# A change to a kernel

A Trainium2 kernel in Tile for eight cores. Each change is traced through the code before it is run; then its result is given, and at the end why.

## The inputs

From the reference program:

~~~python
D_MODEL = 1024
BATCH = 1
SEQ = 512
DEPTH = 2
CTX_LEN = 256
GRID_W = 64
N_DIR = 2
MIX_W = 512
N_BRANCH = 3
HG_HEADS = 4
HG_DK = 128
HG_DV = MIX_W // HG_HEADS
ML_HEADS = 4
ML_DV = MIX_W // ML_HEADS
ML_DQK = ML_DV // 2
LRU_W = MIX_W
LRU_BLOCKS = 8
LRU_BD = LRU_W // LRU_BLOCKS
LRU_C = 8.0
CONV_W = 4
CONV_LEFT = 2
FFN_HIDDEN = ((8 * D_MODEL // 3 + 255) // 256) * 256
CHUNK = 64
EPS = 1e-6
NEG_BIG = -1e30
LB_TINY = 1e-30
IN_SIZES = (
    HG_HEADS * HG_DK,
    HG_HEADS * HG_DV,
    HG_HEADS * HG_DV,
    N_DIR * HG_HEADS * HG_DK,
    ML_HEADS * ML_DQK,
    ML_HEADS * ML_DQK,
    ML_HEADS * ML_DV,
    ML_HEADS * ML_DV,
    N_DIR * ML_HEADS,
    N_DIR * ML_HEADS,
    LRU_W,
    LRU_W,
    N_BRANCH * D_MODEL,
)
N_IN = sum(IN_SIZES)
ML_FGATE_IDX = 9
N_MIX_PARTS = 12
kernel_name = 'hybrid_hgrn2_mlstm_rglru_dit_trunk'
~~~

The reference program's inputs, by name, type and shape, before any split over the cores:

~~~text
x: bfloat16 [1, 512, 1024]
c: bfloat16 [1, 1024]
ctx: bfloat16 [1, 256, 1024]
c_ctx: bfloat16 [1024]
w_ada: bfloat16 [2, 1024, 6144]
b_ada: bfloat16 [2, 6144]
ln1: bfloat16 [2, 1024]
w_in: bfloat16 [2, 1024, 8208]
b_in: bfloat16 [2, 8208]
hg_lb_raw: bfloat16 [2, 2, 512]
hg_norm: bfloat16 [2, 512]
ml_norm: bfloat16 [2, 512]
conv_w: bfloat16 [2, 4, 512]
conv_b: bfloat16 [2, 512]
lru_gate_w: bfloat16 [2, 2, 2, 8, 64, 64]
lru_gate_b: bfloat16 [2, 2, 2, 512]
lru_lambda: bfloat16 [2, 2, 512]
w_branch: bfloat16 [2, 3, 512, 1024]
w_out: bfloat16 [2, 1024, 1024]
ln2: bfloat16 [2, 1024]
w_ffn_in: bfloat16 [2, 1024, 5632]
w_ffn_out: bfloat16 [2, 2816, 1024]
final_norm: bfloat16 [1024]
~~~

## The kernel

This version passes the check below. Parts that the changes do not touch are left out, as marked.

~~~python
from concourse import mybir
import ml_dtypes
import numpy as np
import concourse.bass as bass
from concourse.kernels.custom_comms.mesh import tile_mesh_allgather_device, tile_mesh_alltoall_device
AF = mybir.ActivationFunctionType
ALU = mybir.AluOpType
BF = mybir.dt.bfloat16
F32 = mybir.dt.float32
F16 = mybir.dt.float16
G8 = [list(range(8))]
ALL = ("core_a", "core_b", "hbm")
HEAD = ("core_a", "core_b")
EPS = 1e-6
ET = mybir.EngineType
def input_shard_spec():
    return {
        "x": (None, ALL, None),
        "ctx": (None, ALL, None),
        "w_ada": (None, None, ALL),
        "b_ada": (None, ALL),
        "hg_lb_raw": (None, "hbm", HEAD),
# ... lines 23 to 29 left out
NL = 9
def _consts():
    P = 128
    t = np.arange(P)
    C = np.zeros((P, NL, P), np.float32)
# ... lines 35 to 46 left out
    M = np.zeros((P, 6, 32), np.float32)
# ... lines 48 to 81 left out
def kernel(tc, ins, outs):
    nc = tc.nc
    V, S, GP, PE = nc.vector, nc.scalar, nc.gpsimd, nc.tensor
# ... lines 85 to 91 left out
    def act(out, in_, f, **k):
        return S.activation(out, in_, f, **k)
    with tc.sbuf_pool(name="w", bufs=1) as wp, tc.sbuf_pool(name="a", bufs=1) as ap, tc.psum_pool(name="ps", bufs=6) as pp, tc.psum_pool(name="pg", bufs=2) as pgp, \
            tc.manual_schedule(engines={ET.Activation}):
        _n = [0]
        def ps(shape=(128, 512), dt=F32):
            _n[0] += 1
            return pp.tile(list(shape), dt, tag="ps", name=f"ps{_n[0]}")
        def pg():
            _n[0] += 1
            return pgp.tile([128, 512], F32, tag="pg", name=f"pg{_n[0]}")
        share = {"hv": "hv", "wada0": "hT", "wada1": "E", "xr": "hq", "recvG": "hT", "recvF": "QK", "sendF": "E", "hid0": "qd", "hid1": "sqt",
                 "gifa": "gz0", "nsq": "vT", "xg": "gz1", "XTg": "gz1", "up": "gz1", "lhi": "lhi", "llo": "llo", "kd": "mvT", "kdT": "lhi", "hm": "llo", "mgb": "mvT",
                 "msc": "lhT", "qi": "llT", "osq": "qd", "bT": "qpre", "oo": "E", "rs2": "xc", "mg": "gz0",
                 "h64": "hk", "bcum": "t0", "tv": "nf", "aa": "t1", "la": "t2", "dd": "gz0", "qe": "t1", "Z": "nf",
                 "y2": "t0", "hl": "sqt", "recvO0": "lf", "recvO1": "ii", "recvO2": "nf", "orow": "hq", "kw": "sm0"}
        def T(shape, dt, name, bufs=1):
            tag = share.get(name, name)
            return ap.tile(list(shape), dt, tag=tag, name=name, bufs=bufs)
        ds = nc.sync.dma_start
        das = nc.scalar.dma_start
        CW = NL * 128 + 192
# ... lines 114 to 116 left out
        cb = wp.tile([128, CW], BF, name="cb")
        cid = wp.tile([128, 384], BF, name="cid")
# ... lines 119 to 122 left out
        das(out=xr[0:64, :], in_=ins["x"][0])
        GP.dma_start(out=xr[64:96, :], in_=ins["ctx"][0])
        das(out=pr0[0:16, :], in_=ins["ln1"][:, :].rearrange("l (k p) -> (l k) p", p=128))
        das(out=pr0[16:28, :], in_=ins["b_ada"][:, :].rearrange("l (k p) -> (l k) p", p=128))
        ds(out=w[:], in_=ins["w_ada"][0].rearrange("(k p) n -> p k n", p=128))
        wada = [w]
        core = wp.tile([128, 268], F32, name="core")
# ... lines 130 to 139 left out
        id16 = wp.tile([128, 128], F16, name="id16")
        V.tensor_copy(id16[:], ident)
        id32 = wp.tile([64, 64], F32, name="id32")
        V.tensor_copy(id32[:], ident[0:64, 0:64])
        p_ = ps()
        PE.matmul(p_[:, 0:16], lhsT=prc[:], rhs=ident[0:16, 0:16], start=True, stop=True)
        ptc = wp.tile([128, 16], F32, name="ptc")
# ... lines 147 to 154 left out
        p_ = ps()
        PE.matmul(p_[:, 0:28], lhsT=pr0[:], rhs=ident[0:28, 0:28], start=True, stop=True)
        pt0 = wp.tile([128, 28], F32, name="pt0")
# ... lines 158 to 163 left out
        def rowload(q, t, name, n, src, cols=None):
            if name not in rows:
                rows[name] = (t, rr[t])
                rr[t] += n
            a = rows[name][1]
            pr = pr1 if t == 1 else pr2
            q(out=pr[a:a + n, :] if cols is None else pr[a:a + n, cols[0]:cols[1]], in_=src)
# ... lines 171 to 184 left out
        NW = 11
        WI = {nm: i for i, nm in enumerate(order)}
        def biasload(q, t, nm):
            of, bw, st = wcols[nm]
            for i in range(128 // bw):
                rowload(q, t, "b" + nm, 2, ins["b_in"][:, bass.ds(of + i * st, bw)], (i * bw, i * bw + bw))
# ... lines 191 to 197 left out
        for nm in ("f", "q", "x", "qk", "v", "i"):
            biasload(GP.dma_start, 1, nm)
        assert rr[1] <= 36
        def late_params(dep):
            rowload(ds, 2, "ln2", 16, ins["ln2"][:, :].rearrange("l (k p) -> (l k) p", p=128))
            rowload(ds, 2, "fin", 8, ins["final_norm"][:].rearrange("(k p) -> k p", p=128))
            rowload(ds, 2, "hgn", 2, ins["hg_norm"][:, bass.ds(g * 128, 128)])
            rowload(ds, 2, "mln", 2, ins["ml_norm"][:, bass.ds(g * 128, 128)])
            for nm in ("A0", "M0", "M1", "M2", "A1"):
                biasload(ds, 2, nm)
        big = wp.tile([128, 128], F32, name="big")
        def gate(t, dep):
            GP.tensor_copy(t, dep)
        def load_blocks(l, wt, dep, names):
            W = ins["w_in"][l]
            for nm in names:
                of, bw, st = wcols[nm]
                for i in range(128 // bw):
                    c0 = WI[nm] * 128 + i * bw
                    if dep is not None:
                        gate(wt[0:1, 0, c0:c0 + 1], dep)
                    ds(out=wt[:, :, c0:c0 + bw], in_=W[:, bass.ds(of + i * st, bw)].rearrange("(k p) n -> p k n", p=128))
        def load_win_rest(win, dep):
            load_blocks(0, win[0], dep, order[3:])
        wif_ = wp.tile([128, 8, 64], BF, name="wif")
        V.memset(wif_[:], 0.0)
        gw_ = wp.tile([128, 2, 128], BF, name="gw")
# ... lines 225 to 233 left out
        def load_win(l, dep=None):
            wt = wp.tile([128, 8, NW * 128], BF, tag="win", name=f"win{l}")
            wif, gw = wif_, gw_
            if dep is not None:
                gate(wif[0:1, 0, 0:1], dep)
                gate(wif[0:1, 0, 32:33], dep)
            W = ins["w_in"][l]
            ds(out=wif[:, :, 0:8], in_=W[:, 4096:4104].rearrange("(k p) n -> p k n", p=128))
            ds(out=wif[:, :, 32:40], in_=W[:, 4104:4112].rearrange("(k p) n -> p k n", p=128))
            load_blocks(l, wt, dep, order[0:3] if l == 0 else order)
            for z in range(2):
                for n in range(2):
                    ds(out=gw[64 * n:64 * n + 64, z, 64 * n:64 * n + 64], in_=ins["lru_gate_w"][l, 0, z, n])
            return wt, wif, gw
        def load_wb(l, dep):
            wb = wp.tile([128, 12, 1024], BF, tag="wb", name=f"wb{l}")
            for n in (2, 0, 1):
                gate(wb[0:1, 4 * n, 0:1], dep)
                ds(out=wb[:, 4 * n:4 * n + 4, :], in_=ins["w_branch"][l, n].rearrange("(k p) n -> p k n", p=128))
            return wb
        def load_wo(l, dep):
            wo = wp.tile([128, 8, 1024], BF, tag="wo", name=f"wo{l}")
            gate(wo[0:1, 0, 0:1], dep)
            ds(out=wo[:], in_=ins["w_out"][l].rearrange("(k p) n -> p k n", p=128))
            return wo
        def load_ffn(l, dep):
            wff = wp.tile([128, 8 * 704 + 3072], BF, tag="wf", name=f"wf{l}")
            wi = wff[:, 0:5632].rearrange("p (k n) -> p k n", k=8)
            W = ins["w_ffn_in"][l]
# ... lines 263 to 275 left out
        XT = wp.tile([128, 8, 96], F32, name="XT")
        for h2 in range(2):
# ... lines 278 to 283 left out
        def ada(l, w):
# ... lines 285 to 292 left out
            ma = wp.tile([128, 48, 2], F32, name=f"modall{l}")
# ... lines 294 to 296 left out
        mod = [ada(0, wada[0])]
# ... lines 298 to 301 left out
        def params(t, pr, n):
            p_ = ps()
            PE.matmul(p_[:, 0:n], lhsT=pr[:], rhs=ident[0:n, 0:n], start=True, stop=True)
            a_ = wp.tile([128, n], F32, name=f"pt{t}")
            V.tensor_copy(a_[:], p_[:, 0:n])
            b_ = wp.tile([128, n], F32, name=f"pth{t}")
            V.tensor_scalar(b_[:], p_[:, 0:n], 0.5, None, ALU.mult)
            pts[t] = (a_, b_)
        params(1, pr1, 36)
        def prm(name, i=0, n=1, half=0):
            t, r_ = rows[name]
            return pts[t][half][:, r_ + i:r_ + i + n]
        def hprm(name, i=0, n=1):
            return prm(name, i, n, 1)
        cst = wp.tile([128, 8], F32, name="cst")
        V.memset(cst[:, 0:1], EPS)
        V.memset(cst[:, 1:2], 1e-18)
        V.memset(cst[:, 2:3], 1.0)
        V.memset(cst[:, 3:4], -0.6931471805599453)
        epsc, tinyc, onec, ln2c = cst[:, 0:1], cst[:, 1:2], cst[:, 2:3], cst[:, 3:4]
        V.memset(cst[:, 4:5], LN256)
        ln256c = cst[:, 4:5]
        bqk = wp.tile([128, 2], F32, name="bqk")
        V.tensor_scalar(bqk[:], prm("bqk", 0, 2), scq, None, ALU.mult)
        nbf = wp.tile([128, 2], F32, name="nbf")
        nw = wp.tile([128, 2, 2], F32, name="nw")
        V.tensor_scalar(nbf[:], prm("bf", 0, 2), -1.0, None, ALU.mult)
        mh = wp.tile([128, 4], F32, name="mh")
        V.tensor_scalar(mh[:], core[:, 0:4], 0.5, None, ALU.mult)
        dI = wp.tile([128, 2, 128], F16, name="dI")
        V.tensor_scalar(dI[:, 0, :], ident, m0, None, ALU.mult)
        V.tensor_scalar(dI[:, 1, :], ident, m1, None, ALU.mult)
        lbc = wp.tile([128, 2], F32, name="lbc")
        clam = wp.tile([128, 2, 4], F32, name="clam")
        def setup_small():
            tmp1 = T([128, 2], F32, "tmp1")
            t2 = T([128, 2], F32, "tmp2")
            V.tensor_tensor(tmp1[:, 0:1], prm("lb", 1), prm("lb", 0), ALU.subtract)
            V.tensor_scalar(tmp1[:, 0:1], tmp1[:, 0:1], 43.0, -43.0, ALU.min, ALU.max)
            act(t2[:, 0:1], tmp1[:, 0:1], AF.Exp)
            act(t2[:, 0:1], t2[:, 0:1], AF.Ln, bias=onec)
            V.tensor_scalar(lbc[:, 1:2], t2[:, 0:1], -1.0, None, ALU.mult)
            V.tensor_tensor(t2[:, 0:1], tmp1[:, 0:1], t2[:, 0:1], ALU.subtract)
            act(lbc[:, 0:1], t2[:, 0:1], AF.Exp)
            act(t2[:], prm("lam", 0, 2), AF.Abs)
            act(t2[:], t2[:], AF.Exp, scale=-1.0)
            act(t2[:], t2[:], AF.Ln, bias=onec)
            V.tensor_scalar(tmp1[:], prm("lam", 0, 2), -1.0, 0.0, ALU.mult, ALU.max)
            V.tensor_tensor(t2[:], t2[:], tmp1[:], ALU.add)
            for i, f_ in enumerate((4.0, -4.0, -8.0)):
                V.tensor_scalar(clam[:, :, i], t2[:], f_, None, ALU.mult)
        def norm_mod(groups, gain, shift, out):
            t0_, t1_ = groups[0][0], groups[-1][1]
            N = t1_ - t0_
            sq = T([128, 8, 96], BF, "nsq")
            act(sq[:, :, 0:N], XT[:, :, t0_:t1_], AF.Square)
            xg = T([128, 8, 96], F32, "xg")
            for (a, b, j) in groups:
                V.tensor_tensor(xg[:, :, a:b], XT[:, :, a:b], gain(j).unsqueeze(2).broadcast_to([128, 8, b - a]), ALU.mult)
            p_ = ps()
            for k in range(8):
                PE.matmul(p_[:, 0:N], lhsT=o1024, rhs=sq[:, k, 0:N], start=k == 0, stop=k == 7)
            rs = T([128, 96], F32, "nrs")
            act(rs[:, 0:N], p_[:, 0:N], AF.Ln, bias=epsc)
            act(rs[:, 0:N], rs[:, 0:N], AF.Exp, scale=-0.5)
            dst = out if shift is None else xg
            V.tensor_tensor(dst[:, :, t0_:t1_], xg[:, :, t0_:t1_], rs[:, 0:N].unsqueeze(1).broadcast_to([128, 8, N]), ALU.mult)
            if shift is not None:
                for (a, b, j) in groups:
                    V.tensor_tensor(out[:, :, a:b], xg[:, :, a:b], shift(j).unsqueeze(2).broadcast_to([128, 8, b - a]), ALU.add)
        def warm(hh, n):
            p_ = ps()
            for _ in range(n):
                PE.matmul(p_[0:64, :], lhsT=hh[:, 0, 0:64], rhs=cb[:, 0:512], start=True, stop=True)
        GX, GC = (0, 64, 0), (64, 96, 1)
        def gains(l, lnrow, si):
            gt = T([128, 8, 2], F32, "gain", bufs=2)
            for j in range(2):
                V.scalar_tensor_tensor(gt[:, :, j], mod[l][:, si * 8:si * 8 + 8, j], 1.0, lnrow, ALU.add, ALU.mult)
            return gt
        def modhalf(l):
            mt = T([128, 2, 8, 2], F32, "mhalf", bufs=2)
            for i, mi in enumerate((2, 5)):
                V.tensor_scalar(mt[:, i], mod[l][:, mi * 8:mi * 8 + 8, :], 0.5, None, ALU.mult)
            return mt
        def gather_h(hh, N):
            if N == 96:
                hT = T([128, 8, 8, 96], F16, "hT")
                src = hh
            else:
                hT = T([128, 8, 8, 64], F16, "hT")
                src = T([128, 8, 64], F16, "h64")
                V.tensor_copy(src[:], hh[:, :, 0:64])
            tile_mesh_allgather_device(tc, hT[:].rearrange("p r k t -> p r (k t)"), src[:].rearrange("p k t -> p (k t)"),
                                       "R p f -> S p R f", replica_groups=G8)
            return hT
        for l in range(2):
            last = l == 1
            wt, wif, gw = win
            NP = 64 if last else 96
# ... lines 402 to 424 left out
            if l == 0:
                setup_small()
                load_win_rest(win, dep)
                w1_ = wp.tile([128, 8, 768], BF, tag="wb", name="wada1")
# ... lines 429 to 431 left out
                def mvx(k):
                    return hT[:, :, k, 0:64]
                gifx = gifa[:, :, 0:64]
            else:
                def mvx(k):
                    return hT[:, :, k, 0:64].rearrange("p r t -> p t r")
                gifx = gifa[:, :, 0:64].rearrange("p r t -> p t r")
            def proj(nm, ctx=True, natural=False, psf=ps):
                wi = WI[nm] * 128
                pc = None
                if ctx:
                    pc = psf()
                    for k in range(8):
                        PE.matmul(pc[:, 0:256], lhsT=wt[:, k, wi:wi + 128], rhs=hT[:, :, k, 64:96], start=k == 0, stop=k == 7)
                px = psf()
                for k in range(8):
                    rh = hT[:, :, k, 0:64] if natural else mvx(k)
                    PE.matmul(px[:, :], lhsT=wt[:, k, wi:wi + 128], rhs=rh, start=k == 0, stop=k == 7)
                return pc, px
            def blend(dst, pc, px, b, a0=m0, a1=m1, sl=slice(0, 128), dsl=slice(0, 128)):
                for (pt, lo, hi) in ((pc, 0, 256), (px, 256, 768)):
                    if pt is None:
                        continue
                    n = hi - lo
                    if b is None:
                        act(dst[dsl, lo:hi], pt[sl, 0:n], AF.Copy, scale=a0[sl])
                    else:
                        act(dst[dsl, lo:hi], pt[sl, 0:n], AF.Identity, scale=a0[sl], bias=b[sl])
                    V.scalar_tensor_tensor(dst[dsl, lo:hi], pt[sl, 0:n][:, ::-1], a1[sl], dst[dsl, lo:hi], ALU.mult, ALU.add)
            def transpose768(src, P0, evac, tiles=range(6), idn=id16):
                tiles = list(tiles)
                for b0 in range(0, len(tiles), 4):
                    tl = tiles[b0:b0 + 4]
                    p_ = ps((128, 512), idn.dtype)
                    for i, j in enumerate(tl):
                        PE.transpose(p_[:, i * P0:(i + 1) * P0], src[:, j * 128:(j + 1) * 128], idn[0:P0, 0:P0])
                    evac(p_[:, 0:len(tl) * P0].rearrange("p (j q) -> p j q", q=P0), tl)
# ... lines 469 to 483 left out
            L = T([128, 768], F32, "t2")
# ... lines 485 to 515 left out
            Z = T([96, 768], F32, "Z")
# ... lines 517 to 524 left out
            E = T([128, NL, 768], F16, "E")
            def exps(j):
                for b in range(3):
                    if last and j < 2 and b < 2:
                        continue
                    p_ = ps()
                    PE.matmul(p_[:, 0:384], lhsT=lhT[:, j, :], rhs=Cm[:, 384 * b:384 * b + 384], start=True, stop=False)
                    PE.matmul(p_[:, 0:384], lhsT=llT[:, j, :], rhs=Cm[:, 384 * b:384 * b + 384], start=False, stop=True)
                    act(E[:, 3 * b:3 * b + 3, 128 * j:128 * j + 128], p_[:, 0:384].rearrange("p (l t) -> p l t", l=3), AF.Exp, scale=-1.0)
# ... lines 534 to 554 left out
            for (so, lo, hi) in ((0, 0, 256), (259, 256, 768)):
                n = hi - lo
                p_ = ps()
                for jc in range(4):
                    sh = xl[:, so + jc:so + jc + n]
                    PE.matmul(p_[:, 0:n], lhsT=wcv[:, jc, 0, :], rhs=sh, start=jc == 0, stop=False)
                    PE.matmul(p_[:, 0:n], lhsT=wcv[:, jc, 1, :], rhs=sh[:, ::-1], start=False, stop=jc == 3)
                act(xc[:, lo:hi], p_[:, 0:n], AF.Identity, bias=prm("cbias", l))
            gts = []
            for z in range(2):
                gz = T([128, 768], F32, f"gz{z}")
                for (lo, hi) in ((0, 256), (256, 768)):
                    p_ = ps()
                    PE.matmul(p_[:, 0:hi - lo], lhsT=gw[:, z, :], rhs=xc[:, lo:hi], start=True, stop=True)
                    act(gz[:, lo:hi], p_[:, 0:hi - lo], AF.Tanh, scale=0.5, bias=hprm("gb", 2 * l + z))
                gts.append(gz)
            rz, iz = gts
            tv = T([128, 768], F32, "tv")
            act(tv[:], rz[:], AF.Tanh, scale=clam[:, l, 0:1], bias=clam[:, l, 0:1])
            la = T([128, 768], F32, "la")
            act(la[:], rz[:], AF.Exp, scale=clam[:, l, 1:2], bias=clam[:, l, 1:2])
            aa = T([128, 768], F32, "aa")
            act(aa[:], rz[:], AF.Exp, scale=clam[:, l, 2:3], bias=clam[:, l, 2:3])
            V.scalar_tensor_tensor(tv[:], aa[:], 1.0, tv[:], ALU.add, ALU.mult)
            V.scalar_tensor_tensor(iz[:], iz[:], 1.0, xc[:], ALU.add, ALU.mult)
            QK = T([128, 7, 768], F16, "QK")
            for li, B in enumerate((128, 64, 32, 16, 8, 4, 2)):
                h = B // 2
                for half, src in ((0, hk), (1, hq)):
                    e = E[:, li, C0:768].rearrange("p (n two h) -> p n two h", two=2, h=h)[:, :, half, :]
                    s_ = src[:, C0:768].rearrange("p (n two h) -> p n two h", two=2, h=h)[:, :, half, :]
                    o = QK[:, li, C0:768].rearrange("p (n two h) -> p n two h", two=2, h=h)[:, :, half, :]
# ... lines 587 to 589 left out
            V.tensor_tensor(kd[:], hk[:], E[:, 8, :], ALU.mult)
            V.tensor_tensor(qd[:, C0:768], hq[:, C0:768], E[:, 7, C0:768], ALU.mult)
            kdT = T([128, 6, 128], F16, "kdT")
            transpose768(kd, 128, lambda p, tl: V.tensor_copy(kdT[:, tl[0]:tl[-1] + 1, :], p), range(5))
            cols = ps()
            for j in range(6):
                PE.matmul(cols[:, 3 * j:3 * j + 3], lhsT=Z[:, j * 128:(j + 1) * 128], rhs=zsel, start=True, stop=True)
            col = T([128, 6, 3], F32, "col")
            V.tensor_copy(col[:], cols[:, 0:18].rearrange("p (j c) -> p j c", c=3))
# ... lines 599 to 604 left out
            V.tensor_scalar(arg[:, 12:18], col[:, :, 2], -1.0, LN256, ALU.mult, ALU.add)
            V.tensor_scalar(arg[:, 12:18], arg[:, 12:18], 80.0, None, ALU.min)
            act(arg[:], arg[:], AF.Exp)
            ws, cd, em = arg[:, 0:6], arg[:, 6:12], arg[:, 12:18]
            qe = T([64, 768], F32, "qe")
            V.tensor_tensor(qe[:, C0:768].rearrange("p (j t) -> p j t", t=128), Mx[0:64, C0:768].rearrange("p (j t) -> p j t", t=128),
                            Mend[0:64, J0:6].unsqueeze(2).broadcast_to([64, nj, 128]), ALU.subtract)
            act(qe[:, C0:768], qe[:, C0:768], AF.Exp, scale=-1.0)
            qi_ = T([64, 768], F16, "qi")
            V.tensor_tensor(qi_[:, C0:768], qT[:, C0:768], qe[:, C0:768], ALU.mult)
            dd = T([128, 6, 128], F32, "dd")
            for j in range(J0, 6):
                V.scalar_tensor_tensor(dd[:, j, :], Mx[:, j * 128:(j + 1) * 128], col[:, j, 0:1], big[:], ALU.subtract, ALU.max)
            act(dd[:, J0:6, :], dd[:, J0:6, :], AF.Exp, scale=-1.0)
            S.preload_act_table_set("natural_log_exp_and_others")
            act(tv[:], tv[:], AF.Ln, bias=tinyc)
            act(tv[:], tv[:], AF.Exp, scale=0.5, bias=ln2c)
            V.tensor_tensor(tv[:], tv[:], iz[:], ALU.mult)
            hl = T([128, 768], F16, "hl")
            V.tensor_tensor_scan(hl[:], la[:], tv[:], 0.0, ALU.mult, ALU.add)
            recvO = [None] * 3
            sendO = [T([128, 8, NP], F16, f"sendO{k_}") for k_ in range(3)]
            def send(kind, pcx, pxx):
                so = sendO[kind]
                if not last:
                    act(so[:, :, 64:96], pcx.rearrange("p (s t) -> p s t", t=32), AF.Copy)
                    V.tensor_copy(so[:, :, 0:64], pxx.rearrange("p (s t) -> p s t", t=64))
                else:
                    V.tensor_copy(so[:, :, 0:64], pxx.rearrange("p (t s) -> p s t", s=8))
                exch(kind)
            def exch(kind):
                ro = T([128, 8, NP], F16, f"recvO{kind}")
                tile_mesh_alltoall_device(tc, ro[:], sendO[kind][:], "R p S f -> S p R f", replica_groups=G8)
                recvO[kind] = ro
            ms_ = []
            for pr in range(3):
# ... lines 641 to 653 left out
                for li2 in range(2):
                    li = pr * 2 + li2
                    V.tensor_tensor(mm[:, li2, J0:6, :], p_[:, 0:384].rearrange("p (l j t) -> p l j t", l=2, j=6)[:, li2, J0:6, :],
                                    Mk[:, li, :].unsqueeze(1).broadcast_to([128, nj, 32]), ALU.mult)
                ms_.append(mm)
            V.tensor_tensor(ms_[0][:, :, J0:6, :], ms_[0][:, :, J0:6, :], ms_[1][:, :, J0:6, :], ALU.add)
            V.tensor_tensor(ms_[0][:, :, J0:6, :], ms_[0][:, :, J0:6, :], ms_[2][:, :, J0:6, :], ALU.add)
            for b in range(4):
                sl = slice(32 * b, 32 * b + 32)
                V.tensor_tensor(scT[sl, J0:6, 32 * b:32 * b + 32], ms_[0][sl, 0, J0:6, :], ms_[0][sl, 1, J0:6, :], ALU.add)
            p_ = ps()
            p2 = ps()
            for j in range(J0, 6):
                c0 = j * 128
                PE.matmul(p_[0:64, j * 64:j * 64 + 64], lhsT=QK[:, 0, c0:c0 + 64], rhs=QK[:, 0, c0 + 64:c0 + 128], start=True, stop=True)
                for b in range(2):
                    PE.matmul(p2[64 * b:64 * b + 32, j * 32:j * 32 + 32], lhsT=QK[:, 1, c0 + 64 * b:c0 + 64 * b + 32],
                              rhs=QK[:, 1, c0 + 64 * b + 32:c0 + 64 * b + 64], start=True, stop=True, tile_position=(0, 64 * b))
            act(scT[0:64, J0:6, 64:128], p_[0:64, J0 * 64:384].rearrange("p (j t) -> p j t", t=64), AF.Copy)
            for b in range(2):
                V.tensor_copy(scT[64 * b:64 * b + 32, J0:6, 64 * b + 32:64 * b + 64],
                              p2[64 * b:64 * b + 32, J0 * 32:192].rearrange("p (j t) -> p j t", t=32))
            dps = ps()
            for jj in range(6):
                PE.matmul(dps[:, jj:jj + 1], lhsT=lhT[:, jj, :], rhs=Cm[:, 7 * 128 + 127:7 * 128 + 128], start=True, stop=False)
                PE.matmul(dps[:, jj:jj + 1], lhsT=llT[:, jj, :], rhs=Cm[:, 7 * 128 + 127:7 * 128 + 128], start=False, stop=True)
            dec = T([128, 6], F32, "dec")
            act(dec[:], dps[:, 0:6], AF.Exp, scale=-1.0)
            Sst = []
            prev = None
            for j in range(5):
                p_ = ps()
                PE.matmul(p_[:, 0:128], lhsT=kdT[:, j, :], rhs=hv[:, j, :], start=True, stop=True)
                Sn = T([128, 128], F32, "Sf", bufs=2)
                if prev is None:
                    V.tensor_copy(Sn[:], p_[:, 0:128])
                else:
# ... lines 691 to 694 left out
                prev = Sn
            po_c = None if last else ps()
            po_x = ps()
            for j in range(J0, 6):
                o = po_c[:, j * 128:(j + 1) * 128] if j < 2 else po_x[:, (j - 2) * 128:(j - 1) * 128]
                PE.matmul(o, lhsT=hv[:, j, :], rhs=scT[:, j, :], start=True, stop=j == 0)
                if j > 0:
                    PE.matmul(o, lhsT=Sst[j - 1][:], rhs=qd[:, j * 128:(j + 1) * 128], start=False, stop=True)
            so = sendO[0]
            if not last:
                o, srcc = so[:, :, 64:96], po_c[:, 0:256]
                act(o, srcc.rearrange("p (s t) -> p s t", t=32), AF.Copy, scale=m0)
                V.scalar_tensor_tensor(o, srcc[:, ::-1].rearrange("p (s t) -> p s t", t=32), m1, o, ALU.mult, ALU.add)
                a, b = po_x[:, :].rearrange("p (s t) -> p s t", t=64), po_x[:, ::-1].rearrange("p (s t) -> p s t", t=64)
            else:
                a, b = po_x[:, :].rearrange("p (t s) -> p s t", s=8), po_x[:, ::-1].rearrange("p (t s) -> p s t", s=8)
            o = so[:, :, 0:64]
            act(o, a, AF.Copy, scale=m0)
            V.scalar_tensor_tensor(o, b, m1, o, ALU.mult, ALU.add)
            exch(0)
            sendG = wp.tile([128, 8, 5, NP], F16, tag="wf", name=f"sendG{l}")
            for gi, nm in ((0, "A0"), (2, "M0"), (3, "M1"), (4, "M2"), (1, "A1")):
                pc, px = proj(nm, ctx=not last, natural=True, psf=pg)
                if pc is not None:
                    V.tensor_scalar(sendG[:, :, gi, 64:96], pc[:, 0:256].rearrange("p (s t) -> p s t", t=32), prm("b" + nm, l), None, ALU.add)
                V.tensor_scalar(sendG[:, :, gi, 0:64], px[:, :].rearrange("p (s t) -> p s t", t=64), prm("b" + nm, l), None, ALU.add)
            pl_c = None if last else ps()
            pl_x = ps()
            for (p_, lo, hi) in ((pl_c, 0, 256), (pl_x, 256, 768)):
                if p_ is not None:
                    PE.matmul(p_[:, 0:hi - lo], lhsT=dI[:, 0, :], rhs=hl[:, lo:hi], start=True, stop=False)
                    PE.matmul(p_[:, 0:hi - lo], lhsT=dI[:, 1, :], rhs=hl[:, lo:hi][:, ::-1], start=False, stop=True)
            send(2, None if last else pl_c[:, 0:256], pl_x[:, :])
            msc = T([128, 6, 128], F16, "msc")
            for (ja, jb) in ((J0, 2), (2, 6)):
                if ja == jb:
                    continue
                p_ = ps()
                for j in range(ja, jb):
                    PE.matmul(p_[:, (j - ja) * 128:(j - ja + 1) * 128], lhsT=kT[:, j * 128:(j + 1) * 128], rhs=qT[:, j * 128:(j + 1) * 128], start=True, stop=True)
                V.tensor_tensor(msc[:, ja:jb, :], p_[:, 0:(jb - ja) * 128].rearrange("p (j t) -> p j t", t=128), dd[:, ja:jb, :], ALU.mult)
            kw = T([128, 6, 64], F16, "kw")
            def kw_evac(p, tl):
                V.tensor_tensor(kw[:, tl[0]:tl[-1] + 1, :], p, ws[:, tl[0]:tl[-1] + 1].unsqueeze(2).broadcast_to([128, len(tl), 64]), ALU.mult)
            transpose768(kT, 64, kw_evac, range(5), id32)
            Cst = []
            prev = None
            for j in range(5):
                p_ = ps()
                PE.matmul(p_[0:64, 0:129], lhsT=kw[:, j, :], rhs=mv[:, j, :], start=True, stop=True)
                Cn = T([64, 129], F32, "Cf", bufs=2)
                if prev is None:
                    V.tensor_copy(Cn[:], p_[0:64, 0:129])
                else:
                    V.scalar_tensor_tensor(Cn[:], prev[:], cd[0:64, j:j + 1], p_[0:64, 0:129], ALU.mult, ALU.add)
                Cb = T([64, 129], F16, f"Cb{j}")
                V.tensor_copy(Cb[:], Cn[:])
                Cst.append(Cb)
                prev = Cn
            th = T([128, 8, NP], F16, "th")
            act(th[:], sendG[:, :, 0, :], AF.Tanh, scale=0.5)
            V.tensor_scalar(sendG[:, :, 0, :], sendG[:, :, 0, :], nw[:, 0, l:l + 1], nw[:, 1, l:l + 1], ALU.mult, ALU.add)
            V.scalar_tensor_tensor(sendG[:, :, 0, :], th[:], 1.0, sendG[:, :, 0, :], ALU.add, ALU.mult)
            for gi in (2, 3, 4):
                act(sendG[:, :, gi, :], sendG[:, :, gi, :], AF.Tanh, scale=0.5)
            S.preload_act_table_set("natural_log_exp_and_others")
            recvG = T([128, 8, 5, NP], F16, "recvG")
            tile_mesh_alltoall_device(tc, recvG[:].rearrange("p s k t -> p s (k t)"), sendG[:].rearrange("p s k t -> p s (k t)"),
                                      "R p S f -> S p R f", replica_groups=G8)
            hm = T([128, 6, 128], F16, "hm")
            for j0 in range(J0, 6, 3 if not last else 2):
                js = list(range(j0, min(6, j0 + (3 if not last else 2))))
                n = len(js)
                p_ = ps()
                for i, j in enumerate(js):
                    o = p_[:, i * 129:i * 129 + 129]
                    PE.matmul(o, lhsT=msc[:, j, :], rhs=mv[:, j, :], start=True, stop=j == 0)
                    if j > 0:
                        PE.matmul(o, lhsT=qi_[:, j * 128:(j + 1) * 128], rhs=Cst[j - 1][:], start=False, stop=True)
                pv = p_[:, 0:n * 129].rearrange("p (j c) -> p j c", c=129)
                dn = T([128, 3], F32, "dn", bufs=2)
                V.tensor_copy(dn[:, 0:n], pv[:, :, 128])
                V.scalar_tensor_tensor(dn[:, 0:n], dn[:, 0:n], -1.0, dn[:, 0:n], ALU.mult, ALU.max)
                V.scalar_tensor_tensor(dn[:, 0:n], dn[:, 0:n], 256.0, em[:, js[0]:js[-1] + 1], ALU.mult, ALU.max)
                V.reciprocal(dn[:, 0:n], dn[:, 0:n])
                V.tensor_tensor(hm[:, js[0]:js[-1] + 1, :], pv[:, :, 0:128], dn[:, 0:n].unsqueeze(2).broadcast_to([128, n, 128]), ALU.mult)
            pm_c = None if last else ps()
            pm_x = ps()
            for j in range(J0, 6):
                if j < 2:
                    o, jr = pm_c[:, j * 128:(j + 1) * 128], 1 - j
                else:
                    o, jr = pm_x[:, (j - 2) * 128:(j - 1) * 128], 7 - j
                PE.matmul(o, lhsT=hm[:, j, :], rhs=dI[:, 0, :], start=True, stop=False)
                PE.matmul(o, lhsT=hm[:, jr, :], rhs=dI[:, 1, ::-1], start=False, stop=True)
            send(1, None if last else pm_c[:, 0:256], pm_x[:, :])
            dep = recvO[1][0:1, 0, 0:1]
            wfi, wfo = load_ffn(l, dep)
            if l == 0:
                win = load_win(1, dep)
            gM = recvG[:, :, 2:5, :]
            gA = [recvG[:, 0:8:2, 0, :], recvG[:, 1:8:2, 0, :], recvG[:, 0:8:2, 1, :]]
            y2 = T([128, 4, NP], F32, "y2")
            V.tensor_tensor(y2[:], gA[2], gA[2], ALU.mult)
            V.tensor_scalar(y2[:], y2[:], 0.044715, 1.0, ALU.mult, ALU.add)
            V.tensor_tensor(y2[:], y2[:], gA[2], ALU.mult)
            V.tensor_scalar(y2[:], y2[:], -1.5957691216057308, 43.0, ALU.mult, ALU.min)
            act(y2[:], y2[:], AF.Exp)
            act(y2[:], y2[:], AF.Ln, bias=onec)
            act(y2[:], y2[:], AF.Exp, scale=-1.0)
            V.tensor_tensor(gA[2], y2[:], gA[2], ALU.mult)
            oo = T([128, 3, 4, NP], F32, "oo")
            bT = T([128, 3, 4, NP], F16, "bT")
            mg = T([128, 8, NP], F32, "mg")
            mgb = T([128, 8, NP], F16, "mgb")
            def branch(ni, n):
                V.tensor_tensor(oo[:, n], recvO[n][:, 0:8:2], recvO[n][:, 1:8:2], ALU.add)
                if n == 2:
                    V.tensor_tensor(bT[:, 2], gA[2], oo[:, 2], ALU.mult)
                else:
                    osq = T([128, 4, NP], BF, "osq")
                    act(osq[:], oo[:, n], AF.Square)
                    p_ = ps()
                    PE.matmul(p_[:, 0:4 * NP], lhsT=o128, rhs=osq[:].rearrange("p g t -> p (g t)"), start=True, stop=True)
                    rs2 = T([128, 4, NP], F32, "rs2")
                    act(rs2[:].rearrange("p g t -> p (g t)"), p_[:, 0:4 * NP], AF.Ln, scale=1.0 if n == 0 else 65536.0, bias=epsc)
                    act(rs2[:], rs2[:], AF.Exp, scale=-0.5, bias=0.0 if n == 0 else ln256c)
                    V.tensor_tensor(oo[:, n], oo[:, n], gA[n], ALU.mult)
                    V.tensor_tensor(bT[:, n], rs2[:], oo[:, n], ALU.mult)
                for h2 in range(2):
                    p_ = ps()
                    for kk in range(4):
                        k = h2 * 4 + kk
                        for h in range(4):
                            PE.matmul(p_[:, kk * NP:(kk + 1) * NP], lhsT=wb[:, 4 * n + h, k * 128:(k + 1) * 128], rhs=bT[:, n, h, :], start=h == 0, stop=h == 3)
                    pv = p_[:, 0:4 * NP].rearrange("p (k t) -> p k t", t=NP)
                    gv = gM[:, h2 * 4:h2 * 4 + 4, n, :]
                    if ni == 0:
                        V.scalar_tensor_tensor(mg[:, h2 * 4:h2 * 4 + 4, :], gv, 1.0, pv, ALU.add, ALU.mult)
                    else:
                        mt = T([128, 4, NP], F32, "mt", bufs=2)
                        V.scalar_tensor_tensor(mt[:], gv, 1.0, pv, ALU.add, ALU.mult)
                        o = mg if ni == 1 else mgb
                        V.tensor_tensor(o[:, h2 * 4:h2 * 4 + 4, :], mg[:, h2 * 4:h2 * 4 + 4, :], mt[:], ALU.add)
            branch(0, 2)
            branch(1, 0)
            branch(2, 1)
            up = T([128, 8, 96], F32, "up")
            for h2 in range(2):
                p_ = ps()
                for kk in range(4):
                    k = h2 * 4 + kk
                    for k2 in range(8):
                        PE.matmul(p_[:, kk * NP:(kk + 1) * NP], lhsT=wo[:, k2, k * 128:(k + 1) * 128], rhs=mgb[:, k2, :], start=k2 == 0, stop=k2 == 7)
                pv = p_[:, 0:4 * NP].rearrange("p (k t) -> p k t", t=NP)
                ks = slice(h2 * 4, h2 * 4 + 4)
                for (a, b, j) in (GX,) if last else (GX, GC):
                    V.tensor_tensor(up[:, ks, a:b], pv[:, :, a:b], mhf[:, 0, ks, j:j + 1].broadcast_to([128, 4, b - a]), ALU.mult)
                V.tensor_tensor(XT[:, ks, 0:NP], XT[:, ks, 0:NP], up[:, ks, 0:NP], ALU.add)
            gt2 = gains(l, prm("ln2", 8 * l, 8), 4)
            hh = T([128, 8, 96], F16, "hh")
            norm_mod((GX,) if last else (GX, GC), lambda j: gt2[:, :, j], lambda j: mod[l][:, 24:32, j], hh)
            hT = gather_h(hh, NP)
            warm(hh, 8)
            if l == 0:
                wb, wo = load_wb(1, hT[0:1, 0, 0, 0:1]), load_wo(1, hT[0:1, 0, 0, 0:1])
            fgs = [(0, 32, 0), (32, 64, 0)] if last else [(64, 96, 1), (0, 32, 0), (32, 64, 0)]
            sFa = T([128, 3, 8, 8, 32], F16, "sendF")
            rFa = T([128, 2, 8, 256], F16, "recvF")
            def ffn(gi, ta, tb, j):
                hid = T([128, 3, 256], F16, f"hid{gi % 2}")
                for m in range(3):
                    M = 128 if m < 2 else 96
# ... lines 868 to 876 left out
                for k2 in range(4):
                    p_ = ps()
                    for kk in range(2):
                        k = 2 * k2 + kk
                        for m in range(3):
                            M = 128 if m < 2 else 96
# ... lines 883 to 892 left out
            def reduce(recvF, ta, tb, j):
                p_ = ps()
                for r in range(8):
                    PE.matmul(p_[:, 0:256], lhsT=id16[:], rhs=recvF[:, r, :], start=r == 0, stop=r == 7)
                up = T([128, 8, 96], F32, "up")
                V.tensor_tensor(up[:, :, ta:tb], p_[:, 0:256].rearrange("p (k t) -> p k t", t=32), mhf[:, 1, :, j:j + 1].broadcast_to([128, 8, 32]), ALU.mult)
                V.tensor_tensor(XT[:, :, ta:tb], XT[:, :, ta:tb], up[:, :, ta:tb], ALU.add)
# ... lines 900 to 910 left out
        orow = T([64, 1024], BF, "orow")
        for h2 in range(2):
# ... lines 913 to 916 left out
        oall = wp.tile([64, 8, 1024], BF, tag="wb", name="oall")
# ... lines 918 to 921 left out
~~~

## The check

Each version is built for the chip and then run in the instruction-level simulator with its race detector on. The run must end, and the outputs must be finite and agree with the reference within bounds. A version can fail by a data race, a semaphore race, a deadlock, NaN or inf, wrong values, a read of memory that it has not written, or a refusal by the build. The simulator fills memory that was never written with NaN and refuses most reads of bytes that still belong to an earlier tile. Tile gives a tile its slot at its first write; tiles of one tag take their slots in the order in which the code first writes them, while other ready work may be reordered; a deadlock over slots is found when the kernel is built.

## Change 1, to the kernel above

~~~diff
--- before.py
+++ after.py
@@ -104,7 +104,7 @@
                  "gifa": "gz0", "nsq": "vT", "xg": "gz1", "XTg": "gz1", "up": "gz1", "lhi": "lhi", "llo": "llo", "kd": "mvT", "kdT": "lhi", "hm": "llo", "mgb": "mvT",
                  "msc": "lhT", "qi": "llT", "osq": "qd", "bT": "qpre", "oo": "E", "rs2": "xc", "mg": "gz0",
                  "h64": "hk", "bcum": "t0", "tv": "nf", "aa": "t1", "la": "t2", "dd": "gz0", "qe": "t1", "Z": "nf",
-                 "y2": "t0", "hl": "sqt", "recvO0": "lf", "recvO1": "ii", "recvO2": "nf", "orow": "hq", "kw": "sm0"}
+                 "mt": "t0", "ga": "t0", "hl": "sqt", "recvO0": "lf", "recvO1": "ii", "recvO2": "nf", "orow": "hq", "kw": "sm0"}
         def T(shape, dt, name, bufs=1):
             tag = share.get(name, name)
             return ap.tile(list(shape), dt, tag=tag, name=name, bufs=bufs)
@@ -354,16 +354,17 @@
             t0_, t1_ = groups[0][0], groups[-1][1]
             N = t1_ - t0_
             sq = T([128, 8, 96], BF, "nsq")
-            act(sq[:, :, 0:N], XT[:, :, t0_:t1_], AF.Square)
             xg = T([128, 8, 96], F32, "xg")
-            for (a, b, j) in groups:
-                V.tensor_tensor(xg[:, :, a:b], XT[:, :, a:b], gain(j).unsqueeze(2).broadcast_to([128, 8, b - a]), ALU.mult)
+            for h2 in range(2):
+                ks = slice(4 * h2, 4 * h2 + 4)
+                act(sq[:, ks, 0:N], XT[:, ks, t0_:t1_], AF.Square)
+                for (a, b, j) in groups:
+                    V.tensor_tensor(xg[:, ks, a:b], XT[:, ks, a:b], gain(j)[:, ks].unsqueeze(2).broadcast_to([128, 4, b - a]), ALU.mult)
             p_ = ps()
             for k in range(8):
                 PE.matmul(p_[:, 0:N], lhsT=o1024, rhs=sq[:, k, 0:N], start=k == 0, stop=k == 7)
             rs = T([128, 96], F32, "nrs")
-            act(rs[:, 0:N], p_[:, 0:N], AF.Ln, bias=epsc)
-            act(rs[:, 0:N], rs[:, 0:N], AF.Exp, scale=-0.5)
+            GP.tensor_scalar(rs[:, 0:N], p_[:, 0:N], EPS, -0.5, ALU.add, ALU.pow)
             dst = out if shift is None else xg
             V.tensor_tensor(dst[:, :, t0_:t1_], xg[:, :, t0_:t1_], rs[:, 0:N].unsqueeze(1).broadcast_to([128, 8, N]), ALU.mult)
             if shift is not None:
@@ -577,6 +578,42 @@
             act(aa[:], rz[:], AF.Exp, scale=clam[:, l, 2:3], bias=clam[:, l, 2:3])
             V.scalar_tensor_tensor(tv[:], aa[:], 1.0, tv[:], ALU.add, ALU.mult)
             V.scalar_tensor_tensor(iz[:], iz[:], 1.0, xc[:], ALU.add, ALU.mult)
+            sendG = wp.tile([128, 8, 5, NP], F16, tag="wf", name=f"sendG{l}")
+            def gate_parts(nm):
+                pc, px = proj(nm, ctx=not last, natural=True, psf=pg)
+                r_ = [(slice(0, 64), px[:, :].rearrange("p (s t) -> p s t", t=64))]
+                if pc is not None:
+                    r_.insert(0, (slice(64, 96), pc[:, 0:256].rearrange("p (s t) -> p s t", t=32)))
+                return r_
+            def gate_m(gi):
+                for sl, p in gate_parts(f"M{gi}"):
+                    act(sendG[:, :, 2 + gi, sl], p, AF.Tanh, scale=0.5, bias=hprm(f"bM{gi}", l))
+            def gate_a0():
+                th = T([128, 8, NP], F16, "th")
+                nb = T([128, 1], F32, "nb")
+                V.scalar_tensor_tensor(nb[:], prm("bA0", l), nw[:, 0, l:l + 1], nw[:, 1, l:l + 1], ALU.mult, ALU.add)
+                for sl, p in gate_parts("A0"):
+                    act(th[:, :, sl], p, AF.Tanh, scale=0.5, bias=hprm("bA0", l))
+                    V.tensor_scalar(sendG[:, :, 0, sl], p, nw[:, 0, l:l + 1], nb[:], ALU.mult, ALU.add)
+                V.scalar_tensor_tensor(sendG[:, :, 0, :], th[:], 1.0, sendG[:, :, 0, :], ALU.add, ALU.mult)
+            def gate_a1():
+                ga = T([128, 8, NP], F32, "ga")
+                for sl, p in gate_parts("A1"):
+                    act(ga[:, :, sl], p, AF.Square, bias=prm("bA1", l))
+                    act(sendG[:, :, 1, sl], p, AF.Identity, bias=prm("bA1", l))
+                GP.tensor_scalar(ga[:], ga[:], 0.035677408136300125, 0.7978845608028654, ALU.mult, ALU.add)
+                GP.tensor_tensor(ga[:], ga[:], sendG[:, :, 1, :], ALU.mult)
+                def fin():
+                    act(ga[:], ga[:], AF.Tanh)
+                    V.scalar_tensor_tensor(sendG[:, :, 1, :], ga[:], 1.0, sendG[:, :, 1, :], ALU.add, ALU.mult)
+                return fin
+            def gate_exch():
+                recvG = T([128, 8, 5, NP], F16, "recvG")
+                tile_mesh_alltoall_device(tc, recvG[:].rearrange("p s k t -> p s (k t)"), sendG[:].rearrange("p s k t -> p s (k t)"),
+                                          "R p S f -> S p R f", replica_groups=G8)
+                return recvG
+            a1_fin = gate_a1()
+            gate_a0()
             QK = T([128, 7, 768], F16, "QK")
             for li, B in enumerate((128, 64, 32, 16, 8, 4, 2)):
                 h = B // 2
@@ -616,9 +653,7 @@
             for j in range(J0, 6):
                 V.scalar_tensor_tensor(dd[:, j, :], Mx[:, j * 128:(j + 1) * 128], col[:, j, 0:1], big[:], ALU.subtract, ALU.max)
             act(dd[:, J0:6, :], dd[:, J0:6, :], AF.Exp, scale=-1.0)
-            S.preload_act_table_set("natural_log_exp_and_others")
-            act(tv[:], tv[:], AF.Ln, bias=tinyc)
-            act(tv[:], tv[:], AF.Exp, scale=0.5, bias=ln2c)
+            GP.tensor_scalar(tv[:], tv[:], 0.0625, 0.5, ALU.mult, ALU.pow)
             V.tensor_tensor(tv[:], tv[:], iz[:], ALU.mult)
             hl = T([128, 768], F16, "hl")
             V.tensor_tensor_scan(hl[:], la[:], tv[:], 0.0, ALU.mult, ALU.add)
@@ -673,6 +708,8 @@
             for b in range(2):
                 V.tensor_copy(scT[64 * b:64 * b + 32, J0:6, 64 * b + 32:64 * b + 64],
                               p2[64 * b:64 * b + 32, J0 * 32:192].rearrange("p (j t) -> p j t", t=32))
+            gate_m(0)
+            a1_fin()
             dps = ps()
             for jj in range(6):
                 PE.matmul(dps[:, jj:jj + 1], lhsT=lhT[:, jj, :], rhs=Cm[:, 7 * 128 + 127:7 * 128 + 128], start=True, stop=False)
@@ -700,6 +737,7 @@
                 PE.matmul(o, lhsT=hv[:, j, :], rhs=scT[:, j, :], start=True, stop=j == 0)
                 if j > 0:
                     PE.matmul(o, lhsT=Sst[j - 1][:], rhs=qd[:, j * 128:(j + 1) * 128], start=False, stop=True)
+            gate_m(1)
             so = sendO[0]
             if not last:
                 o, srcc = so[:, :, 64:96], po_c[:, 0:256]
@@ -712,12 +750,7 @@
             act(o, a, AF.Copy, scale=m0)
             V.scalar_tensor_tensor(o, b, m1, o, ALU.mult, ALU.add)
             exch(0)
-            sendG = wp.tile([128, 8, 5, NP], F16, tag="wf", name=f"sendG{l}")
-            for gi, nm in ((0, "A0"), (2, "M0"), (3, "M1"), (4, "M2"), (1, "A1")):
-                pc, px = proj(nm, ctx=not last, natural=True, psf=pg)
-                if pc is not None:
-                    V.tensor_scalar(sendG[:, :, gi, 64:96], pc[:, 0:256].rearrange("p (s t) -> p s t", t=32), prm("b" + nm, l), None, ALU.add)
-                V.tensor_scalar(sendG[:, :, gi, 0:64], px[:, :].rearrange("p (s t) -> p s t", t=64), prm("b" + nm, l), None, ALU.add)
+            gate_m(2)
             pl_c = None if last else ps()
             pl_x = ps()
             for (p_, lo, hi) in ((pl_c, 0, 256), (pl_x, 256, 768)):
@@ -725,6 +758,8 @@
                     PE.matmul(p_[:, 0:hi - lo], lhsT=dI[:, 0, :], rhs=hl[:, lo:hi], start=True, stop=False)
                     PE.matmul(p_[:, 0:hi - lo], lhsT=dI[:, 1, :], rhs=hl[:, lo:hi][:, ::-1], start=False, stop=True)
             send(2, None if last else pl_c[:, 0:256], pl_x[:, :])
+            S.preload_act_table_set("natural_log_exp_and_others")
+            recvG = gate_exch()
             msc = T([128, 6, 128], F16, "msc")
             for (ja, jb) in ((J0, 2), (2, 6)):
                 if ja == jb:
@@ -751,16 +786,6 @@
                 V.tensor_copy(Cb[:], Cn[:])
                 Cst.append(Cb)
                 prev = Cn
-            th = T([128, 8, NP], F16, "th")
-            act(th[:], sendG[:, :, 0, :], AF.Tanh, scale=0.5)
-            V.tensor_scalar(sendG[:, :, 0, :], sendG[:, :, 0, :], nw[:, 0, l:l + 1], nw[:, 1, l:l + 1], ALU.mult, ALU.add)
-            V.scalar_tensor_tensor(sendG[:, :, 0, :], th[:], 1.0, sendG[:, :, 0, :], ALU.add, ALU.mult)
-            for gi in (2, 3, 4):
-                act(sendG[:, :, gi, :], sendG[:, :, gi, :], AF.Tanh, scale=0.5)
-            S.preload_act_table_set("natural_log_exp_and_others")
-            recvG = T([128, 8, 5, NP], F16, "recvG")
-            tile_mesh_alltoall_device(tc, recvG[:].rearrange("p s k t -> p s (k t)"), sendG[:].rearrange("p s k t -> p s (k t)"),
-                                      "R p S f -> S p R f", replica_groups=G8)
             hm = T([128, 6, 128], F16, "hm")
             for j0 in range(J0, 6, 3 if not last else 2):
                 js = list(range(j0, min(6, j0 + (3 if not last else 2))))
@@ -794,33 +819,27 @@
                 win = load_win(1, dep)
             gM = recvG[:, :, 2:5, :]
             gA = [recvG[:, 0:8:2, 0, :], recvG[:, 1:8:2, 0, :], recvG[:, 0:8:2, 1, :]]
-            y2 = T([128, 4, NP], F32, "y2")
-            V.tensor_tensor(y2[:], gA[2], gA[2], ALU.mult)
-            V.tensor_scalar(y2[:], y2[:], 0.044715, 1.0, ALU.mult, ALU.add)
-            V.tensor_tensor(y2[:], y2[:], gA[2], ALU.mult)
-            V.tensor_scalar(y2[:], y2[:], -1.5957691216057308, 43.0, ALU.mult, ALU.min)
-            act(y2[:], y2[:], AF.Exp)
-            act(y2[:], y2[:], AF.Ln, bias=onec)
-            act(y2[:], y2[:], AF.Exp, scale=-1.0)
-            V.tensor_tensor(gA[2], y2[:], gA[2], ALU.mult)
-            oo = T([128, 3, 4, NP], F32, "oo")
             bT = T([128, 3, 4, NP], F16, "bT")
-            mg = T([128, 8, NP], F32, "mg")
-            mgb = T([128, 8, NP], F16, "mgb")
+            mt = T([128, 3, 8, NP], F16, "mt")
+            pu = [pg(), pg()]
             def branch(ni, n):
-                V.tensor_tensor(oo[:, n], recvO[n][:, 0:8:2], recvO[n][:, 1:8:2], ALU.add)
+                po = ps()
+                for i in range(2):
+                    PE.matmul(po[:, 0:4 * NP], lhsT=id16[:], rhs=recvO[n][:, i:8:2, :], start=i == 0, stop=i == 1)
+                pov = po[:, 0:4 * NP].rearrange("p (g t) -> p g t", t=NP)
                 if n == 2:
-                    V.tensor_tensor(bT[:, 2], gA[2], oo[:, 2], ALU.mult)
+                    V.tensor_tensor(bT[:, 2], gA[2], pov, ALU.mult)
                 else:
                     osq = T([128, 4, NP], BF, "osq")
-                    act(osq[:], oo[:, n], AF.Square)
+                    act(osq[:], pov, AF.Square)
                     p_ = ps()
                     PE.matmul(p_[:, 0:4 * NP], lhsT=o128, rhs=osq[:].rearrange("p g t -> p (g t)"), start=True, stop=True)
+                    oo = T([128, 4, NP], F32, "oo")
+                    V.tensor_tensor(oo[:], gA[n], pov, ALU.mult)
                     rs2 = T([128, 4, NP], F32, "rs2")
                     act(rs2[:].rearrange("p g t -> p (g t)"), p_[:, 0:4 * NP], AF.Ln, scale=1.0 if n == 0 else 65536.0, bias=epsc)
                     act(rs2[:], rs2[:], AF.Exp, scale=-0.5, bias=0.0 if n == 0 else ln256c)
-                    V.tensor_tensor(oo[:, n], oo[:, n], gA[n], ALU.mult)
-                    V.tensor_tensor(bT[:, n], rs2[:], oo[:, n], ALU.mult)
+                    V.tensor_tensor(bT[:, n], rs2[:], oo[:], ALU.mult)
                 for h2 in range(2):
                     p_ = ps()
                     for kk in range(4):
@@ -828,25 +847,19 @@
                         for h in range(4):
                             PE.matmul(p_[:, kk * NP:(kk + 1) * NP], lhsT=wb[:, 4 * n + h, k * 128:(k + 1) * 128], rhs=bT[:, n, h, :], start=h == 0, stop=h == 3)
                     pv = p_[:, 0:4 * NP].rearrange("p (k t) -> p k t", t=NP)
-                    gv = gM[:, h2 * 4:h2 * 4 + 4, n, :]
-                    if ni == 0:
-                        V.scalar_tensor_tensor(mg[:, h2 * 4:h2 * 4 + 4, :], gv, 1.0, pv, ALU.add, ALU.mult)
-                    else:
-                        mt = T([128, 4, NP], F32, "mt", bufs=2)
-                        V.scalar_tensor_tensor(mt[:], gv, 1.0, pv, ALU.add, ALU.mult)
-                        o = mg if ni == 1 else mgb
-                        V.tensor_tensor(o[:, h2 * 4:h2 * 4 + 4, :], mg[:, h2 * 4:h2 * 4 + 4, :], mt[:], ALU.add)
+                    V.scalar_tensor_tensor(mt[:, n, h2 * 4:h2 * 4 + 4, :], gM[:, h2 * 4:h2 * 4 + 4, n, :], 1.0, pv, ALU.add, ALU.mult)
+                for h2 in range(2):
+                    for k in range(8):
+                        o = pu[k // 4][:, (k % 4) * NP:(k % 4 + 1) * NP]
+                        for k2 in range(4 * h2, 4 * h2 + 4):
+                            PE.matmul(o, lhsT=wo[:, k2, k * 128:(k + 1) * 128], rhs=mt[:, n, k2, :], start=ni == 0 and k2 == 0, stop=ni == 2 and k2 == 7)
             branch(0, 2)
             branch(1, 0)
             branch(2, 1)
+            S.preload_act_table_set("exp_and_others")
             up = T([128, 8, 96], F32, "up")
             for h2 in range(2):
-                p_ = ps()
-                for kk in range(4):
-                    k = h2 * 4 + kk
-                    for k2 in range(8):
-                        PE.matmul(p_[:, kk * NP:(kk + 1) * NP], lhsT=wo[:, k2, k * 128:(k + 1) * 128], rhs=mgb[:, k2, :], start=k2 == 0, stop=k2 == 7)
-                pv = p_[:, 0:4 * NP].rearrange("p (k t) -> p k t", t=NP)
+                pv = pu[h2][:, 0:4 * NP].rearrange("p (k t) -> p k t", t=NP)
                 ks = slice(h2 * 4, h2 * 4 + 4)
                 for (a, b, j) in (GX,) if last else (GX, GC):
                     V.tensor_tensor(up[:, ks, a:b], pv[:, :, a:b], mhf[:, 0, ks, j:j + 1].broadcast_to([128, 4, b - a]), ALU.mult)
~~~

### Trace

1. Diff in order.
 - `share`: `y2` leaves tag `t0`; `mt` and `ga` join it.
 - `norm_mod`: square and gain split into two halves of k; Ln/Exp replaced by one `GP.tensor_scalar` from `p_` into `rs`.
 - After `iz`: `sendG` (tag `wf`) and the gate helpers are defined; `gate_a1()` and `gate_a0()` run there; new tile `nb`; banks from `pg`.
 - `tv`: preload and Ln/Exp replaced by a GpSimd power.
 - `gate_m(0)`, `a1_fin()`, `gate_m(1)`, `gate_m(2)` placed later; the old gate loop goes.
 - The preload and `gate_exch()` move after `send(2, ...)`; the old `th`/tanh/exchange block goes.
 - Branch: `y2`, `mg`, `mgb` go; `po` sums receives on PE; `mt` becomes [128, 3, 8, NP] F16; `pu` holds two `pg` banks across three branches.
 - New `S.preload_act_table_set("exp_and_others")`; `up` reads `pu`.

2. `norm_mod` halves. `ks` is 0:4, then 4:8. The first trip squares `XT[:, 0:4, t0_:t1_]` into `sq[:, 0:4, 0:N]`; the last covers 4:8. Together all eight k are written before the matmuls read `sq[:, k, 0:N]` for k = 0..7. `gain(j)[:, ks]` has shape [128, 4], matching `broadcast_to([128, 4, b - a])`. The halves cover the whole.

3. The new rsqrt: `GP.tensor_scalar(rs[:, 0:N], p_[:, 0:N], EPS, -0.5, ALU.add, ALU.pow)`. Is each operand legal for its engine? `GP` is `nc.gpsimd`. `rs` is an SBUF tile. `p_` is `ps()`, drawn from `pp`, which is `tc.psum_pool(name="ps", bufs=6)`, and the lines just above write it by `PE.matmul(p_[:, 0:N], lhsT=o1024, ...)`. So the GpSimd input lies in PSUM, 96 or 64 fp32 columns. The Trainium skill (PSUM) states that GpSimd has no PSUM port, and that any GpSimd op with a PSUM operand fails the back end's verifier. The engine is named explicitly, so nothing reroutes it as `nc.any` would be. `norm_mod` is called in printed code for both layers (`norm_mod((GX,) if last else (GX, GC), ... hh)`), so the instruction is always emitted. This is a refusal at build. The arithmetic itself, (mean + EPS)^-0.5, equals the old Exp(-0.5 Ln).

4. `tv`: `GP.tensor_scalar(tv[:], tv[:], 0.0625, 0.5, ALU.mult, ALU.pow)`. Both sides are the SBUF tile `tv`, so the step 3 objection does not apply. The value is 0.25·sqrt(tv); the old one was exp(0.5 ln + ln 0.5) = 0.5·sqrt. Is the factor 2 lost? The A1 gate now sends (1 + tanh)·x, which is twice gelu, where the old code formed x·sigmoid, gelu itself. 0.25 × 2 = 0.5. The product in `bT[:, 2]` matches, and the inner constants agree: 0.79788 × 0.044715 = 0.035677. The factor is accounted for.

5. A0 and M gates. `nb` = b·nw0 + nw1, and p·nw0 + nb = (p + b)·nw0 + nw1, the old form. `th` is tanh(0.5p + 0.5b), with `hprm` being the halved bias. `gate_m(gi)` writes slot 2 + gi, so 2, 3, 4 for gi = 0, 1, 2. Slots 0 and 1 come from `gate_a0` and `a1_fin`. All five slots over columns 0:NP are written before `gate_exch()`: `sl` is 0:64 plus 64:96 when `pc` exists.

6. Tag order. `sendG` takes tag `wf` earlier; in layer 1 the previous holder is layer 0's `wf0`, whose readers in layer 0's FFN precede it in the code. `load_ffn` for the same layer comes after `gate_exch`, as before. In `t0`, `ga` is [128, 8, 96] F32 = 3072 bytes and is finished by `a1_fin()`, before `mt` (4608 bytes) is first written. `bcum`'s uses lie in left-out lines; nothing is concluded from them. The `t0` growth is less than the removed `mt` pair, 2 × 1536.

7. `pg` banks. Two slots; each `gate_parts` takes at most two, and its evacuations follow at once. `pu = [pg(), pg()]` is written only after gate M2. The branches use `ps`, not `pg`, until `up` reads `pu`. No cycle appears there. `po` lives within its own branch, which draws two or three more `ps` tiles, under six.

8. `pu` accumulation. The flag is `start=ni == 0 and k2 == 0`. Bank `pu[0]` holds k = 0..3 at columns 0, NP, 2NP, 3NP. Branch 0, h2 = 0: k = 0 runs k2 = 0 (start) and 1..3. Then k = 1, k2 = 0 starts in the same bank. Does that disturb k = 0? The Trainium skill (PSUM) says a first matmul clears the bits, not the data, over the whole 2 KiB bank on the written quadrants, here all four. So after k = 3 only columns 3NP:4NP keep their bits. At h2 = 1, k = 0, k2 = 4 runs with `start=False` on clear bits and overwrites: the k2 = 0..3 sum of branch 0 is lost. The same holds for k = 1 and 2, while k = 3 accumulates properly. `pu[1]` repeats this for k = 4, 5, 6. Branches 1 and 2 then add correctly to the wrong partials. The old loop finished all eight k2 of one k before the next start, so it had no such loss. On the chip wrong sums follow.

9. Branch remainder. `osq` reads `pov` on ScalarE and `oo` reads it on VectorE, both legal PSUM readers, with one PSUM input each. `mt[:, n, ...]` covers both h2 before its matmuls read it. `wo` is fp16/bf16-mixed with `mt` in the same manner as with F16 `mgb` before.

10. Weighing. Two faults stand. Step 8 would give wrong values on the chip on every schedule. Step 3 puts a PSUM operand on GpSimd, which the hardware rules forbid, and is met while building, before anything runs. The forecast is a refusal by the build at the GpSimd read of `p_` in `norm_mod`, with step 8's fault in `pu` behind it.

Verdict before the run: the build refuses it (chance of passing: 2 in 100).

### Result

The version was refused by the build.

~~~text
AssertionError: tensor_scalar on nc.gpsimd: op0=add and op1=pow must each be one of bypass, add, subtract, mult, max, min, is_equal, is_gt, is_ge, is_le, is_lt, the Pool engine's TENSOR_SCALAR op set (neuron-cc: NCC_IXCG966 "Instruction engine check failed (Pool)"; a bit-vector op pair is a Vector-engine-only form there, NCC_IBIR766). not_equal and the bit-vector ops run on nc.vector.tensor_scalar; divide, pow, mod and abs_max on neither engine's tensor_scalar
~~~

## Why change 1 failed

Another version passed the same check. Against the failing version (the hunks that bear on the fault; one other is left out):

~~~diff
--- before.py
+++ after.py
@@ -321,6 +321,8 @@
         epsc, tinyc, onec, ln2c = cst[:, 0:1], cst[:, 1:2], cst[:, 2:3], cst[:, 3:4]
         V.memset(cst[:, 4:5], LN256)
         ln256c = cst[:, 4:5]
+        V.memset(cst[:, 5:6], 0.5)
+        halfc = cst[:, 5:6]
         bqk = wp.tile([128, 2], F32, name="bqk")
         V.tensor_scalar(bqk[:], prm("bqk", 0, 2), scq, None, ALU.mult)
         nbf = wp.tile([128, 2], F32, name="nbf")
@@ -364,7 +366,8 @@
             for k in range(8):
                 PE.matmul(p_[:, 0:N], lhsT=o1024, rhs=sq[:, k, 0:N], start=k == 0, stop=k == 7)
             rs = T([128, 96], F32, "nrs")
-            GP.tensor_scalar(rs[:, 0:N], p_[:, 0:N], EPS, -0.5, ALU.add, ALU.pow)
+            act(rs[:, 0:N], p_[:, 0:N], AF.Ln, bias=epsc)
+            act(rs[:, 0:N], rs[:, 0:N], AF.Exp, scale=-0.5)
             dst = out if shift is None else xg
             V.tensor_tensor(dst[:, :, t0_:t1_], xg[:, :, t0_:t1_], rs[:, 0:N].unsqueeze(1).broadcast_to([128, 8, N]), ALU.mult)
             if shift is not None:
@@ -577,7 +580,8 @@
             aa = T([128, 768], F32, "aa")
             act(aa[:], rz[:], AF.Exp, scale=clam[:, l, 2:3], bias=clam[:, l, 2:3])
             V.scalar_tensor_tensor(tv[:], aa[:], 1.0, tv[:], ALU.add, ALU.mult)
-            V.scalar_tensor_tensor(iz[:], iz[:], 1.0, xc[:], ALU.add, ALU.mult)
+            GP.tensor_scalar(iz[:], iz[:], 0.5, 0.5, ALU.mult, ALU.add)
+            GP.tensor_tensor(iz[:], iz[:], xc[:], ALU.mult)
             sendG = wp.tile([128, 8, 5, NP], F16, tag="wf", name=f"sendG{l}")
             def gate_parts(nm):
                 pc, px = proj(nm, ctx=not last, natural=True, psf=pg)
@@ -600,8 +604,8 @@
                 ga = T([128, 8, NP], F32, "ga")
                 for sl, p in gate_parts("A1"):
                     act(ga[:, :, sl], p, AF.Square, bias=prm("bA1", l))
-                    act(sendG[:, :, 1, sl], p, AF.Identity, bias=prm("bA1", l))
-                GP.tensor_scalar(ga[:], ga[:], 0.035677408136300125, 0.7978845608028654, ALU.mult, ALU.add)
+                    act(sendG[:, :, 1, sl], p, AF.Identity, scale=0.5, bias=hprm("bA1", l))
+                GP.tensor_scalar(ga[:], ga[:], 0.07135481627260025, 1.5957691216057308, ALU.mult, ALU.add)
                 GP.tensor_tensor(ga[:], ga[:], sendG[:, :, 1, :], ALU.mult)
                 def fin():
                     act(ga[:], ga[:], AF.Tanh)
@@ -653,7 +657,7 @@
             for j in range(J0, 6):
                 V.scalar_tensor_tensor(dd[:, j, :], Mx[:, j * 128:(j + 1) * 128], col[:, j, 0:1], big[:], ALU.subtract, ALU.max)
             act(dd[:, J0:6, :], dd[:, J0:6, :], AF.Exp, scale=-1.0)
-            GP.tensor_scalar(tv[:], tv[:], 0.0625, 0.5, ALU.mult, ALU.pow)
+            GP.tensor_tensor(tv[:], tv[:], halfc.broadcast_to([128, 768]), ALU.pow)
             V.tensor_tensor(tv[:], tv[:], iz[:], ALU.mult)
             hl = T([128, 768], F16, "hl")
             V.tensor_tensor_scan(hl[:], la[:], tv[:], 0.0, ALU.mult, ALU.add)
~~~

The message rejects a `tensor_scalar` on `nc.gpsimd` with op0=add and op1=pow. Only one printed line has that pair: `GP.tensor_scalar(rs[:, 0:N], p_[:, 0:N], EPS, -0.5, ALU.add, ALU.pow)` in `norm_mod`. The build checks both ops against the engine's op set: `pow` is not among the Pool engine's TENSOR_SCALAR ops, and the message says it runs on neither engine's `tensor_scalar`. That rule comes from the message.

The same line breaks a second rule, from the Trainium skill's PSUM page: `p_` is a PSUM tile, and GpSimd cannot touch PSUM. The message does not mention it.

`GP.tensor_scalar(tv[:], tv[:], 0.0625, 0.5, ALU.mult, ALU.pow)` holds the same forbidden op with op0=mult; likely it would be refused next (not run).

The repair puts `norm_mod` back on ScalarE as Ln then Exp(-0.5), which removes both the `pow` and GpSimd's read of PSUM; ScalarE may read `p_` there. The `tv` power becomes a GpSimd `tensor_tensor` against `halfc.broadcast_to([128, 768])`, a form that passed. Since 0.0625 to the power 0.5 is 0.25, the lost factor is put back by `iz` (0.5) and the halved A1 gate (0.5). The first change removes the reported refusal; the second removes the other `pow` in a GpSimd `tensor_scalar`.

On a chip. The build refuses this version, so no program exists and nothing reaches a chip.

The trace in hindsight. The refusal was reached by another cause on the right line: step 3 rested on `p_` lying in PSUM, while the message objects to `pow`. The PSUM objection is sound by the skill page but is not what was reported.

Step 3's "The arithmetic itself ... equals the old" checked the value of `pow`, not its legality. Step 4's "the step 3 objection does not apply" is true of PSUM, yet that line carries `pow` too.

Step 10's "Two faults stand" left `pow` out of the count, in both lines that carry it.

Step 8 named a second fault, not run: four groups of NP columns (96 in layer 0, 64 in layer 1) in one bank, each starting at k2 = 0. No printed hunk of the passing version touches that line and one hunk is left out, so the runs shown neither confirm nor refute it.

Step 6 left `bcum`'s uses open, in left-out lines; the result does not settle them.

To carry over. When an elementwise step is moved to GpSimd, check each ALU op against that instruction's op set on that engine, as well as whether every operand lies outside PSUM.
